# A change to a kernel

A Trainium2 kernel in raw Bass. Each change is traced through the code before it is run; then its result is given, and at the end why.

## The inputs

From the reference program:

~~~python
D_MODEL = 1024
BATCH = 1
SEQ = 512
DEPTH = 2
DEC_BATCH = 8
DEC_SEQ = 16
PAST_LEN = 512
CHUNK = 64
QBLOCK = 128
N_A = DEPTH // 2
N_B = DEPTH - N_A
H_A = 4
DK_A = D_MODEL // 2 // H_A
DV_A = D_MODEL // H_A
KD_A = H_A * DK_A
VD_A = H_A * DV_A
GATE_RANK = 16
GATE_TAU = 16.0
IN_A = 2 * KD_A + 2 * VD_A + GATE_RANK
H_B = 8
NOPE = 128
ROPE = 64
V_B = D_MODEL // H_B
VD_B = H_B * V_B
Q_LORA = 384
KV_LORA = 256
IN_B = Q_LORA + VD_B
ROPE_BASE = 10000.0
EPS = 1e-6
kernel_name = "yoco_gla_mla_streaming_step"
_drawn_inputs = setup_inputs
def setup_inputs(seed: int = 0) -> dict:
    key = jax.random.key(seed)
    ks = jax.random.split(key, 24)
    f32 = jnp.float32
    def w(k, shape, fan_in):
        return jax.random.normal(k, shape, f32) * (fan_in ** -0.5)
    def g(k, shape):
        return 1.0 + 0.05 * jax.random.normal(k, shape, f32)
    return {
        "x_prompt": jax.random.normal(ks[0], (BATCH, SEQ, D_MODEL), f32),
        "x_sample": jax.random.normal(ks[1], (DEC_BATCH, DEC_SEQ, D_MODEL), f32),
        "state_gla": jax.random.normal(ks[2], (N_A, DEC_BATCH, H_A, DK_A, DV_A), f32),
        "cache_ckv": jax.random.normal(ks[3], (DEC_BATCH, PAST_LEN, KV_LORA), f32),
        "cache_krope": jax.random.normal(ks[4], (DEC_BATCH, PAST_LEN, ROPE), f32),
        "a_norm_pre": g(ks[5], (N_A, D_MODEL)),
        "a_w_in": w(ks[6], (N_A, D_MODEL, IN_A), D_MODEL),
        "a_w_gate2": w(ks[7], (N_A, GATE_RANK, KD_A), GATE_RANK),
        "a_b_gate": 0.1 * jax.random.normal(ks[8], (N_A, KD_A), f32),
        "a_head_norm": g(ks[9], (N_A, VD_A)),
        "a_w_out": w(ks[10], (N_A, VD_A, D_MODEL), VD_A),
        "a_norm_post": g(ks[11], (N_A, D_MODEL)),
        "kv_norm": g(ks[12], (D_MODEL,)),
        "kv_w_down": w(ks[13], (D_MODEL, KV_LORA + ROPE), D_MODEL),
        "kv_latent_norm": g(ks[14], (KV_LORA,)),
        "kv_w_uk": w(ks[15], (KV_LORA, H_B * NOPE), KV_LORA),
        "kv_w_uv": w(ks[16], (KV_LORA, VD_B), KV_LORA),
        "b_norm_pre": g(ks[17], (N_B, D_MODEL)),
        "b_w_in": w(ks[18], (N_B, D_MODEL, IN_B), D_MODEL),
        "b_q_norm": g(ks[19], (N_B, Q_LORA)),
        "b_w_uq": w(ks[20], (N_B, Q_LORA, H_B * (NOPE + ROPE)), Q_LORA),
        "b_w_out": w(ks[21], (N_B, VD_B, D_MODEL), VD_B),
        "b_norm_post": g(ks[22], (N_B, D_MODEL)),
    }
def setup_inputs(seed=0):
    import zlib
    import numpy as np
    out = dict(_drawn_inputs(seed))
    spreads = {}
    factors = {}
    for name, (base, spread) in spreads.items():
        noise = np.random.default_rng([zlib.crc32(name.encode()), seed]).standard_normal(out[name].shape)
        drawn = base * np.exp(spread * noise) if base else spread * noise
        out[name] = __import__('jax').numpy.asarray(drawn.astype(out[name].dtype))
    for name, factor in factors.items():
        out[name] = (out[name] * factor).astype(out[name].dtype)
    return out
~~~

## The kernel

This version passes the check below. Parts that the changes do not touch are left out, as marked.

~~~python
import concourse.bass as bass
from concourse import mybir
from contextlib import ExitStack
P = 128
D = 1024
KD = D // P
SEQ = 512
SB, SL = 8, 16
PAST = 512
NP = SEQ // P
NT = NP + 1
TOK = NT * P
HALF = TOK // 2
HA, DK, DV = 4, 128, 256
RANK = 16
HB, NOPE, ROPE, VB = 8, 128, 64, 128
RH = ROPE // 2
QL, KL = 384, 256
KQ, KC = QL // P, KL // P
EPS = 1e-6
NEG = -float(2 ** 120)
SCALE = (NOPE + ROPE) ** -0.5
PIECE = 1024
NSTAGE = 3
NBANK = 4
def columns(sizes):
    out, at = {}, 0
    for name, n in sizes:
        out[name] = (at, at + n)
        at += n
    return out, at
CONST, NCONST = columns((("ident", P), ("mask_p", P), ("mask_s", P), ("member", SB), ("cos", NT * RH), ("sin", NT * RH)))
CONST_R, NCONST_R = columns((("cum_p", P + 2), ("cum_s", P + 2), ("early", P), ("late", P), ("ones", P), ("others", 2 * P)))
def slabs():
    def halves(w, base, gain):
        return [[(w, k, k + 4, base, 256, gain)] for k in (0, 4)]
    def nope(h):
        return ("b_w_uq", 0, KQ, h * (NOPE + ROPE), NOPE, "b_q_norm"), ("kv_w_uk", 0, KC, h * NOPE, NOPE, None)
    out = {"glr": [[("a_w_in", 0, KD, 2 * HA * DK + 2 * HA * DV, RANK, "a_norm_pre")]]}
    for h in range(HA):
        qk = [[("a_w_in", 0, KD, h * DK, DK, "a_norm_pre")], [("a_w_in", 0, KD, (HA + h) * DK, DK, "a_norm_pre")]]
        v, g = (halves("a_w_in", base + h * DV, "a_norm_pre") for base in (2 * HA * DK, 2 * HA * DK + HA * DV))
        for name, x in ((("v", h), v), (("qk", h), qk), (("g", h), g)) if h == 0 else ((("qk", h), qk), (("v", h), v), (("g", h), g)):
            out[name] = x
    for s in range(4):
        out["wo", "A", s] = halves("a_w_out", s * 256, "a_head_norm")
    out["kvc"] = halves("kv_w_down", 0, "kv_norm")
    out["kvr"] = [[("kv_w_down", 0, KD, KL, ROPE, "kv_norm")]]
    out["ql0"] = halves("b_w_in", 0, "b_norm_pre")
    out["ql1"] = [[("b_w_in", 0, KD, 256, 128, "b_norm_pre")]]
    gb = {("gb", s): halves("b_w_in", QL + s * 256, "b_norm_pre") for s in range(4)}
    uqr = [[("uq_rope", 0, KQ, h * ROPE, 4 * ROPE, "b_q_norm")] for h in (0, 4)]
    pre = {("pre", p): [list(nope(2 * p + i)) for i in range(2)] for p in range(HB // 2)}
    for name in (("gb", 3), ("gb", 2), "uqr", ("pre", 0), ("gb", 1), ("pre", 1), ("gb", 0), ("pre", 2), ("pre", 3)):
        out[name] = uqr if name == "uqr" else gb.get(name) or pre[name]
    for h in range(HB):
        out["hd", h] = [[*nope(h), ("kv_w_uv", h % 2, h % 2 + 1, (h // 2) * 2 * VB, 2 * VB, None)]]
    out["uv"] = [[("kv_w_uv", k, k + 1, 0, HB * VB, None)] for k in range(KC)]
    for s in range(4):
        out["wo", "B", s] = halves("b_w_out", s * 256, None)
    return out
SLABS = slabs()
SLAB_NO = {name: n for n, name in enumerate(SLABS)}
PIECES = [(name, j) for name, pieces in SLABS.items() for j in range(len(pieces))]
PIECE_NO = {p: n for n, p in enumerate(PIECES)}
SLAB_NAMES = list(SLABS)
def stage_counts():
    count, out = [0] * NSTAGE, []
    for n, (name, j) in enumerate(PIECES):
        for w, k0, k1, *_ in SLABS[name][j]:
            count[n % NSTAGE] += 16 * (k1 - k0 if w == "uq_rope" else 1)
        out.append(count[n % NSTAGE])
    return out
STAGE_COUNT = stage_counts()
def steps():
    out = []
    def load(name):
        out.extend(("piece", name, j) for j in range(len(SLABS[name])))
# ... lines 79 to 94 left out
        last = h + 1 == HA
# ... lines 96 to 118 left out
def project_out(out, load, ph):
# ... lines 120 to 124 left out
    for t in range(NT + 2):
# ... lines 126 to 129 left out
        if ph == "A" and 0 <= t - 1 < NT:
            out += [("rx", t - 1)]
        if t < NT:
            out += [("r", ph, t), ("keep", t) if ph == "A" else ("oy", t)]
        if ph == "A" and t == NT - 1:
            load("kvc")
            load("kvr")
def latent_layer(out, load):
    out += [("lc",), ("lcs",)]
    load("ql0")
    out += [("lr",)]
    load("ql1")
    out += [("cn",), ("och",), ("qa",), ("qas",)]
    load(("gb", 3))
    out += [("qb",), ("qs",)]
    load(("gb", 2))
    out += [("gb", 3, 0), ("cT", 0), ("cT", 1), ("gb", 3, 1), ("cT", 2), ("cT", 3), ("cT", 4)]
    load("uqr")
    out += [("gb", 2, 0)] + [("qT", t) for t in range(NT)] + [("gb", 2, 1)]
    load(("pre", 0))
    out += [("qr", 0), ("qr", 1), ("qrT", 0), ("qr", 2), ("qrT", 1), ("qr", 3), ("qrT", 2), ("qr", 4)]
    load(("gb", 1))
    out += [("qns", 0), ("wt", 0), ("qrT", 3)]
    load(("pre", 1))
    out += [("gb", 1, 0), ("qrT", 4), ("qabs", 0), ("gb", 1, 1)]
    load(("gb", 0))
    out += [("qns", 1), ("wt", 1)]
    load(("pre", 2))
    out += [("gb", 0, 0), ("qabs", 1), ("gb", 0, 1)]
    load(("pre", 3))
    out += [("qns", 2), ("wt", 2)]
    load(("hd", 0))
    out += [("ldc", 0), ("ldc", 1), ("qabs", 2), ("qns", 3), ("wt", 3)]
    load(("hd", 1))
    out += [("ct", 0), ("cr", 0), ("qn", 0), ("kh", 0), ("vh", 0), ("qabs", 3)]
    for h in range(HB):
        more = h + 1 < HB
        out += [("S", h, 0), ("S", h, 1), ("ss", h), ("cs", h), ("N", h, 0), ("N", h, 1)]
        if h:
            out += [("cx", h - 1)]
        if more:
            out += [("qn", h + 1)]
        out += [("T", h, 0), ("T", h, 1), ("st", h)]
        if more:
            out += [("kh", h + 1)]
            load(("hd", h + 2) if h + 2 < HB else "uv")
        out += [("sv", h)] if not more else []
        out += [("O", h), ("Oh", h)]
        if more:
            out += [("ct", h + 1), ("cr", h + 1)]
            if h + 2 < HB:
                out += [("ldc", h + 2)]
            if h % 2:
                out += [("vh", h // 2 + 1)]
            out += [("sv", h)]
    out += [("cx", SB - 1), ("ldk",)]
    load(("wo", "B", 0))
    out += [("so",), ("soh",)]
    load(("wo", "B", 1))
PARTS = {
    "const": ("act",), "piece": ("sp", "pool", "act", "dve"), "lds": ("sp",), "sts": ("sp",), "stp": ("sp",), "ldr": ("sp",),
    "och": ("sp",), "ldc": ("sp",), "oy": ("sp",), "keep": ("sp",), "ldk": ("sp",), "yt": ("pe", "act"), "qns": ("pe", "act", "dve"), "xn": ("act", "pool", "dve"), "xT": ("pe", "act", "dve"), "glr": ("pe", "act"),
    "z": ("pe", "dve", "act"), "ln": ("act",), "lg": ("dve",), "c": ("pe", "act"), "e": ("act",),
    "q": ("pe", "dve", "act"), "k": ("pe", "dve", "act"), "qlo": ("dve",), "klo": ("dve",),
    "v": ("pe", "act", "dve"), "vs": ("pe", "act", "dve"), "kT": ("pe", "act", "dve"), "sc": ("pe", "dve", "act"),
    "sclo": ("dve",), "gt": ("pe", "act", "dve"), "gts": ("pe", "act", "dve"), "U": ("pe", "dve", "act"),
    "Slo": ("dve",), "os": ("pe", "act", "pool", "dve"), "o": ("pe", "act", "pool", "dve"), "Us": ("pe", "dve"),
    "oT": ("pe", "act", "dve"), "y": ("pe", "act", "dve"), "ys": ("pe", "act", "dve"), "r": ("pool", "dve", "act"),
    "rx": ("pool", "dve"), "lc": ("pe", "act", "pool", "dve"), "lcs": ("pe", "act", "pool", "dve"), "lr": ("pe", "dve"),
    "cn": ("act", "dve"), "cT": ("pe", "act", "dve"), "qa": ("pe", "act", "dve"), "qas": ("pe", "act", "dve"),
    "qb": ("pe", "act", "dve"), "qs": ("pool", "dve"), "gb": ("pe", "act", "dve"),
    "qT": ("pe", "act", "dve"), "qr": ("pe", "dve"), "qrT": ("pe", "act", "dve"), "qn": ("pe", "act", "dve"),
    "wt": ("pe", "act"), "N": ("dve",), "Oh": ("act", "dve"), "cx": ("pe", "act", "dve"), "soh": ("act", "dve"), "kh": ("pe", "act", "dve"), "vh": ("pe", "act", "dve"), "qabs": ("pe", "act", "dve"),
    "S": ("pe", "dve", "act"), "T": ("pe", "act", "dve"), "O": ("pe", "dve"), "ct": ("pe", "act", "dve"),
    "cr": ("pe", "act", "dve"), "ss": ("pe", "dve", "act"), "cs": ("pool",),
    "st": ("pe", "act", "dve"), "sv": ("pe", "dve"), "so": ("pe", "dve"),
}
def parts(step):
    if step[0] == "piece" and not any(w[5] for w in SLABS[step[1]][step[2]]):
        return ("sp", "act", "dve")
    return PARTS[step[0]]
LAST_READER = {k: [e for e in p if e in ("act", "dve")][-1] for k, p in PARTS.items() if "pe" in p}
LAST_READER.update({k: "dve" for k in ("q", "k", "sc", "U")})
LAST_READER["S"] = LAST_READER["ss"] = LAST_READER["z"] = "act"
STEPS = steps()
assert len(set(STEPS)) == len(STEPS)
def count_parts():
    at = {e: {} for e in ("pe", "act", "dve", "pool")}
    for s in STEPS:
        for e in at.keys() & set(parts(s)):
            at[e][s] = len(at[e]) + 1
    return at
AT = count_parts()
def read_out(step):
    return ("dve", "r", *step[1:]) if step[0] == "yt" else (LAST_READER[step[0]], *step)
BANKED = [s for s in STEPS if "pe" in PARTS[s[0]]]
BANK_NO = {s: n for n, s in enumerate(BANKED)}
USERS = {"glr": ("glr",), "kvc": ("lcs",), "kvr": ("lr",), "ql0": ("qas",), "ql1": ("qb",), "uqr": ("qr", NT - 1), "uv": ("so",)}
for _h in range(HA):
    USERS["qk", _h], USERS["v", _h], USERS["g", _h] = ("k", _h), ("vs", _h), ("gts", _h)
for _ph in "AB":
    for _s in range(4):
        USERS["wo", _ph, _s] = ("ys", _ph, _s) if _s < 2 else ("yt", _ph, NT - 1)
for _s in range(4):
    USERS["gb", _s], USERS["pre", _s] = ("gb", _s, 1), ("wt", _s)
for _h in range(HB):
    USERS["hd", _h] = ("kh", _h) if _h % 2 else ("vh", _h // 2)
STAT = {}
# ... lines 238 to 242 left out
NSTAT = max(b for _, b in STAT.values())
UNITS = ((3, 0), (2, 1))
KEY_UNITS = ((0, 3), (1, 2))
def program(nc, dram, outs):
    fp32, fp32r = mybir.dt.float32, mybir.dt.float32r
    ALU, ACT, AX = mybir.AluOpType, mybir.ActivationFunctionType, mybir.AxisListType
    MUL, ADD, SUB = ALU.mult, ALU.add, ALU.subtract
    (y_prompt, y_sample, st_prompt, st_sample, ckv_prompt, krope_prompt, ckv_sample, krope_sample) = outs
    kept = nc.dram_tensor("kept_rows", (P, NT, D), fp32, kind="Internal").ap()
    w_dram = {n: dram[n].rearrange("(k p) n -> p k n", p=P) for n in
              ("kv_w_down", "kv_w_uk", "kv_w_uv")}
    for n in ("a_w_in", "a_w_out", "b_w_in", "b_w_uq", "b_w_out"):
        w_dram[n] = dram[n][0].rearrange("(k p) n -> p k n", p=P)
    uq_rope = w_dram["b_w_uq"].rearrange("p k (h n) -> p k h n", n=NOPE + ROPE)
    ctx = ExitStack()
    with ctx:
        def sem(name):
            return ctx.enter_context(nc.semaphore(name))
        place = [-(-nc.sbuf_base // 64) * 64]
        def sb(name, shape, dt=fp32):
            size = 4
            for n in shape[1:]:
                size *= n
            at = place[0]
            place[0] += -(-size // 32) * 32
            assert place[0] <= nc.sbuf_usable_end, (name, place[0])
            return nc.alloc_sbuf_tensor_at(name, shape, dt, offset=at)
        def pair(name, shape):
            return sb(name + "_hi", shape, fp32r), sb(name + "_lo", shape, fp32r)
        def raw(ap):
            return ap.bitcast(fp32)
        def over(ap, n):
            return ap.unsqueeze(2).to_broadcast([ap.shape[0], ap.shape[1], n])
        def times(ap, n):
            return ap.unsqueeze(1).to_broadcast([ap.shape[0], n, ap.shape[1]])
        stage = [sb(f"stage{i}", [P, PIECE]) for i in range(NSTAGE)]
        slab_at = [place[0] + 8 * PIECE * i for i in range(4)]
# ... lines 280 to 282 left out
        gain = {n: sb("gain_" + n, [P, k]) for n, k in
                (("a_norm_pre", KD), ("a_head_norm", KD), ("kv_norm", KD), ("b_norm_pre", KD), ("b_q_norm", KQ))}
# ... lines 285 to 289 left out
        junk = sb("junk", [P, D])
# ... lines 291 to 295 left out
        hat = pair("hat", [P, KD, TOK])
# ... lines 297 to 316 left out
        place[0] = z_at
# ... lines 318 to 320 left out
        place[0] = phase_at
# ... lines 322 to 332 left out
        krn = sb("krn", [P, NT, ROPE])
        thb = sb("thb", [P, 2 * TOK])
# ... lines 335 to 337 left out
        qln = flat_rows[:, 0:NT * QL].rearrange("p (t n) -> p t n", n=QL)
        gateT = flat_rows.rearrange("p (h n) -> p h n", n=TOK)
        place[0] = rows_at
        oT_lo = sb("oT_lo", [P, HB, TOK], fp32r)
        place[0] = qlT_at
        y_rows = sb("y_rows", [P, NT, D])
        place[0] = qS_at
# ... lines 345 to 347 left out
        place[0] = qS_s_at
        oS_s = sb("oS_s", [P, HB, P], fp32r)
        place[0] = temp_at
        qrn, rtmp = sb("qrn", [P, HB * ROPE]), sb("rtmp", [P, HB * ROPE])
        place[0] = temp_at
        pT = [pair(f"pT{i}", [P, TOK]) for i in range(2)]
        prob = [sb(f"prob{i}", [P, NT, P]) for i in range(2)]
        place[0] = hat_at
# ... lines 356 to 358 left out
        cn = pair("cn", [P, PAST // P, KL])
# ... lines 360 to 362 left out
        sprob = sb("sprob", [P, NT, P])
        ctxn = sb("ctxn", [P, KL])
        assert place[0] <= phase_at
        place[0] = hat_at
        xB = sb("xB", [P, NT, D])
        place[0] = slab_at[2] + 4 * PIECE
        vN_hi = sb("vN_hi", [P, NP, 2 * VB], fp32r)
        place[0] = slab_at[3] + 4 * PIECE
        vN_lo = sb("vN_lo", [P, NP, 2 * VB], fp32r)
        vN = (vN_hi, vN_lo)
        craw = []
        for i in range(2):
            place[0] = slab_at[i] + 4 * PIECE
            craw.append(sb(f"craw{i}", [P, PAST // P, KL]))
        place[0] = gate_at
        kraw = [sb(f"kraw{i}", [P, PAST // P, ROPE]) for i in range(2)]
        pb = [ctx.enter_context(nc.psum_tensor(f"bank{i}", [P, 2, 512], fp32)) for i in range(NBANK)]
        flat = [b[:, :, :].rearrange("p a n -> p (a n)") for b in pb]
        def cst(name, p=P):
            a, b = CONST[name]
            return const[0:p, a:b]
        def cst_r(name, p=P):
            a, b = CONST_R[name]
            return const_r[0:p, a:b]
        ident = cst("ident")
        def rotary_to(t, p):
            return qS[p, :, t * P:(t + 1) * P] if t < NP else qS_s[p, :, :, :].rearrange("p b h n -> p h b n")
        def rotary_from(row, t):
            v = row[0:ROPE, :].rearrange("p (h n) -> p h n", n=P)
            return v if t < NP else v.rearrange("p h (b n) -> p h b n", n=SL)
        def by_stream(x, h):
            return x.rearrange("p k b (h n) -> p k b h n", n=SL)[:, :, :, h, :]
        def S1(name, src=None, t=None):
            a, b = STAT[name]
            src = stat if src is None else src
            return src[:, a:b] if t is None else src[:, a + t:a + t + 1]
# ... lines 399 to 401 left out
        stage_in = [sem(f"stage{i}_in") for i in range(NSTAGE)]
# ... lines 403 to 406 left out
        def after(eng, who, *step):
            eng.wait_ge(done[who], AT[who][step])
        def before_bank(eng, step):
            n = BANK_NO[step]
            if n >= NBANK:
                after(eng, *read_out(BANKED[n - NBANK]))
            return pb[n % NBANK], flat[n % NBANK]
        def banks(step):
            n = BANK_NO[step] % NBANK
            return pb[n], flat[n]
        def weights(name):
            return slab[SLAB_NO[name] % 2]
        def used(name, j):
            return sum((w[2] - w[1]) * w[4] for w in SLABS[name][j])
        block = ctx.enter_context(nc.Block())
        @block.sync
        def _(sp):
            def load_piece(name, j):
                n = PIECE_NO[name, j]
                if n >= NSTAGE:
                    after(sp, "dve", "piece", *PIECES[n - NSTAGE])
                at = 0
                for w, k0, k1, c0, nc_, _g in SLABS[name][j]:
                    size = (k1 - k0) * nc_
                    if w == "uq_rope":
                        h0 = c0 // ROPE
                        for k in range(k0, k1):
                            sp.dma_start(stage[n % NSTAGE][:, at + k * nc_:at + (k + 1) * nc_].rearrange("p (h n) -> p h n", n=ROPE),
                                         uq_rope[:, k, h0:h0 + 4, NOPE:NOPE + ROPE]).then_inc(stage_in[n % NSTAGE], 16)
                    else:
                        sp.dma_start(stage[n % NSTAGE][:, at:at + size].rearrange("p (k n) -> p k n", n=nc_),
                                     w_dram[w][:, k0:k1, c0:c0 + nc_]).then_inc(stage_in[n % NSTAGE], 16)
                    at += size
            def load_x(t):
                sp.dma_start(rows[:, t, :], dram["x_prompt"][0, t * P:(t + 1) * P, :] if t < NP
                             else dram["x_sample"].rearrange("b l d -> (b l) d")).then_inc(x_in[t], 16)
# ... lines 443 to 445 left out
            sp.dma_start(const_raw[:, :], dram["const_r"]).then_inc(consts_in, 16)
            for n, g in gain.items():
                sp.dma_start(g[:, :], dram[n]).then_inc(gains_in, 16)
            load_piece(*PIECES[0])
# ... lines 450 to 453 left out
            sp.dma_start(post[:, :], dram["a_norm_post"].to_broadcast([P, D])).then_inc(post_in, 16)
            sp.dma_start(lat_gain[:, :], dram["kv_latent_norm"].unsqueeze(0).to_broadcast([P, KL])).then_inc(post_in, 16)
            for name, j in PIECES[1:2]:
                load_piece(name, j)
            for step in STEPS:
# ... lines 459 to 492 left out
                    sp.dma_start(xB[:, :, :], kept).then_inc(rest_in, 16)
                elif kind == "och":
                    after(sp, "dve", "lcs")
                    after(sp, "dve", "lr")
                    after(sp, "dve", "r", "A", NT - 1)
                    sp.dma_start(post[:, :], dram["b_norm_post"].to_broadcast([P, D])).then_inc(post_in, 16)
                    sp.dma_start(ckv_prompt[0].rearrange("(t p) n -> p t n", p=P), ckvn[:, 0:NP, :]).then_inc(latent_out, 16)
                    sp.dma_start(ckv_sample.rearrange("b l n -> (b l) n"), ckvn[:, NP, :]).then_inc(latent_out, 16)
                    sp.dma_start(krope_prompt[0].rearrange("(t p) n -> p t n", p=P), krn[:, 0:NP, :]).then_inc(latent_out, 16)
                    sp.dma_start(krope_sample.rearrange("b l n -> (b l) n"), krn[:, NP, :]).then_inc(latent_out, 16)
                elif kind == "ldc":
                    b = step[1]
                    if b < 2:
# ... lines 506 to 521 left out
        def _(pool):
            own = [0]
            def link(ins):
                own[0] += 1
                ins.then_inc(pool_own, 1)
                pool.wait_ge(pool_own, own[0])
            def rms(name, width, count, factor=1.0):
                s, r = S1(name), S1(name, stat2)
                link(pool.tensor_scalar(r, s, 1.0 / width, EPS, MUL, ADD))
                if factor == 1.0:
                    return pool.tensor_tensor(r, r, minus_half[:, 0:count], ALU.pow)
                link(pool.tensor_tensor(r, r, minus_half[:, 0:count], ALU.pow))
                return pool.tensor_scalar(r, r, factor, None, MUL)
            pool.memset(q_own[:, :, :], 0.0).then_inc(own_set, 1)
            pool.memset(glrT[:, :], 1.0).then_inc(ones_set, 1)
            link(pool.memset(minus_half[:, :], -0.5))
            pool.wait_ge(gains_in, 16 * len(gain))
            for step in STEPS:
                if "pool" not in parts(step):
                    continue
                kind = step[0]
                if kind == "piece":
                    _, name, j = step
                    n = PIECE_NO[name, j]
                    pool.wait_ge(stage_in[n % NSTAGE], STAGE_COUNT[n])
                    at = 0
                    for w, k0, k1, c0, cols, g in SLABS[name][j]:
                        if g:
                            v = stage[n % NSTAGE][:, at:at + (k1 - k0) * cols].rearrange("p (k n) -> p k n", n=cols)
                            last = pool.tensor_tensor(v, v, over(gain[g][:, k0:k1], cols), MUL)
                        at += (k1 - k0) * cols
                elif kind == "xn":
                    after(pool, "act", *step)
                    last = rms(("x", step[1]), D, 1)
# ... lines 556 to 578 left out
                elif kind == "rx":
                    after(pool, "act", "r", "A", step[1])
                    last = rms(("x1", step[1]), D, 1)
                elif kind in ("lc", "lcs"):
                    after(pool, "act", *step)
                    a, _b = STAT["lat",]
                    a, m = (a, NP) if kind == "lc" else (a + NP, 1)
                    s, r = stat[:, a:a + m], stat2[:, a:a + m]
                    link(pool.tensor_scalar(r, s, 1.0 / KL, EPS, MUL, ADD))
                    last = pool.tensor_tensor(r, r, minus_half[:, 0:m], ALU.pow)
                elif kind == "qs":
                    after(pool, "act", "qb")
                    s, r = S1(("qa",)), S1(("qa",), stat2)
                    link(pool.tensor_tensor(r, s, S1(("qb",)), ADD))
                    link(pool.tensor_scalar(r, r, 1.0 / QL, EPS, MUL, ADD))
                    last = pool.tensor_tensor(r, r, minus_half[:, 0:NT], ALU.pow)
                last.then_inc(done["pool"], 1)
                pool.wait_ge(done["pool"], AT["pool"][step])
        @block.scalar
        def _(act):
            def copy(out, in_):
                return act.activation(out, in_, ACT.Copy)
            act.wait_ge(consts_in, 32)
            for step in STEPS:
# ... lines 603 to 611 left out
                elif kind == "piece":
                    _, name, j = step
                    n = PIECE_NO[name, j]
                    if who == "sp":
                        act.wait_ge(stage_in[n % NSTAGE], STAGE_COUNT[n])
                    if name == "uv":
                        after(act, "pe", "cr", SB - 1)
# ... lines 619 to 703 left out
                elif kind == "cT":
                    t = step[1]
                    c = slice(t * P, (t + 1) * P)
                    copy(cT[0][:, :, c], bank[:, 0, 0:KL].rearrange("p (k n) -> p k n", n=P))
                    copy(krS[0:ROPE, c], bank[0:ROPE, 1, 0:P])
                    last = copy(krS[ROPE:P, c], bank[0:ROPE, 1, 0:P])
                elif kind in ("qa", "qas", "qb"):
                    m = QL - 256 if kind == "qb" else 256
                    for i, t in enumerate({"qa": range(NP), "qas": [NP], "qb": range(NT)}[kind]):
                        last = act.activation(junk[:, i * m:(i + 1) * m], row[:, i * m:(i + 1) * m], ACT.Square,
                                              accum_out=S1(("qb" if kind == "qb" else "qa",), t=t))
                elif kind == "qT":
                    t = step[1]
                    last = copy(qlT[0][:, :, t * P:(t + 1) * P], bank[:, 0, 0:QL].rearrange("p (k n) -> p k n", n=P))
                elif kind == "gb":
                    _, s, j = step
                    if s != 3:
                        after(act, "dve", "gb", s + 1, j)
                    last = act.activation(thb[:, j * TOK:(j + 1) * TOK].rearrange("p (a n) -> p a n", a=2), bank[:, :, 0:HALF], ACT.Tanh, scale=0.5)
                elif kind == "qrT":
                    t = step[1]
                    if t == 0:
                        act.wait_ge(kept_out, 16 * NT)
                    last = copy(rotary_to(t, slice(0, ROPE)), rotary_from(row, t))
                elif kind == "qn":
                    last = copy(qN[0][:, :], bank[:, 0, :])
                elif kind == "qns":
# ... lines 731 to 771 left out
        def _(dve):
            own = [0]
            def link(ins):
                own[0] += 1
                ins.then_inc(dve_own, 1)
                dve.wait_ge(dve_own, own[0])
            def tt(out, a, b, op):
                return dve.tensor_tensor(out, a, b, op)
            def low(lo, full, hi):
                return dve.tensor_tensor(lo, full, raw(hi), SUB)
            def rotate(out, src, tables, scratch):
                cos, sin = tables
                m = src.shape[1]
                t1, t2 = (scratch[:, i * m * RH:(i + 1) * m * RH].rearrange("p (m n) -> p m n", n=RH) for i in range(2))
                a, b = src[:, :, 0:RH], src[:, :, RH:ROPE]
                tt(t1, a, cos, MUL)
                link(tt(t2, b, sin, MUL))
                link(tt(out[:, :, 0:RH], t1, t2, SUB))
                tt(t1, b, cos, MUL)
                link(tt(t2, a, sin, MUL))
                return tt(out[:, :, RH:ROPE], t1, t2, ADD)
            dve.wait_ge(consts_in, 32)
            for step in STEPS:
# ... lines 795 to 907 left out
                elif kind == "rx":
                    t = step[1]
                    last = dve.tensor_scalar(rows[:, t, :], x1[:, t, :], S1(("x1", t), stat2), None, MUL)
                elif kind in ("lc", "lcs"):
                    dve.wait_ge(state_out, 16 * HA)
                    dve.wait_ge(final_out, 16 * HA)
                    for i, t in enumerate(range(NP) if kind == "lc" else [NP]):
                        last = dve.scalar_tensor_tensor(ckvn[:, t, :], row[:, i * KL:(i + 1) * KL], S1(("lat",), stat2, t), lat_gain[:, :], MUL, MUL)
                elif kind == "lr":
                    v = bank[:, 0, 0:NT * ROPE].rearrange("p (t n) -> p t n", n=ROPE)
                    last = rotate(krn[:, :, :], v, [cst(n).rearrange("p (t n) -> p t n", n=RH) for n in ("cos", "sin")],
                                  thb)
                elif kind == "cn":
                    last = low(cn_s[1][:, :], ckvn[:, NP, :], cn_s[0][:, :])
                elif kind == "cT":
                    t = step[1]
                    c = slice(t * P, (t + 1) * P)
                    low(cT[1][:, :, c], bank[:, 0, 0:KL].rearrange("p (k n) -> p k n", n=P), cT[0][:, :, c])
                    last = low(krL[:, c], bank[0:ROPE, 1, 0:P], krS[0:ROPE, c])
                elif kind in ("qa", "qas", "qb"):
                    c = slice(256, QL) if kind == "qb" else slice(0, 256)
                    m = c.stop - c.start
                    t = {"qa": slice(0, NP), "qas": slice(NP, NT), "qb": slice(0, NT)}[kind]
                    n = t.stop - t.start
                    last = dve.tensor_copy(qln[:, t, c], row[:, 0:n * m].rearrange("p (t n) -> p t n", n=m))
                elif kind == "qs":
                    for t in range(NT):
                        last = dve.tensor_scalar(qln[:, t, :], qln[:, t, :], S1(("qa",), stat2, t), None, MUL)
                elif kind == "qT":
                    t = step[1]
                    c = slice(t * P, (t + 1) * P)
                    last = low(qlT[1][:, :, c], bank[:, 0, 0:QL].rearrange("p (k n) -> p k n", n=P), qlT[0][:, :, c])
                elif kind == "gb":
                    _, s, j = step
# ... lines 942 to 974 left out
                    last = dve.tensor_scalar(S1(("S", h, u), stat2), S1(("S", h, u)), -SCALE, None, MUL)
# ... lines 976 to 1017 left out
        def _(pe):
            def mm3(out, a, b, first, last):
                pe.matmul(out, a[0], b[0], start=first, stop=False)
                pe.matmul(out, a[0], b[1], start=False, stop=False)
                return pe.matmul(out, a[1], b[0], start=False, stop=last)
            def cut(pair_, *idx):
                return tuple(x[idx] for x in pair_)
            A_ = slice(None)
            def natural(row, name, tiles, cols, kts, src):
                w = [x[:, 0:kts * cols].rearrange("p (k n) -> p k n", n=cols) for x in weights(name)]
                for i, t in enumerate(tiles):
                    for k in range(kts):
                        last = mm3(row[:, i * cols:(i + 1) * cols], cut(src, A_, k, slice(t * P, (t + 1) * P)) if src else outT(k, t),
                                   cut(w, A_, k), k == 0, k == kts - 1)
                return last
            def outT(k, t):
                return qS[:, k, t * P:(t + 1) * P] if t < NP else oS_s[:, k, :], oT_lo[:, k, t * P:(t + 1) * P]
            def ready(name):
                after(pe, "dve", "piece", name, len(SLABS[name]) - 1)
            for step in STEPS:
                if "pe" not in parts(step):
                    continue
                kind = step[0]
# ... lines 1041 to 1126 left out
                elif kind == "yt":
                    _, ph, t = step
                    for i, s in enumerate((2, 3)):
                        ready(("wo", ph, s))
                        last = natural(bank[:, 0, i * 256:(i + 1) * 256], ("wo", ph, s), [t], 256, KD, hat if ph == "A" else None)
                elif kind in ("lc", "lcs"):
                    ready("kvc")
                    after(pe, "dve", "xT", "B", NT - 1)
                    last = natural(row, "kvc", range(NP) if kind == "lc" else [NP], KL, KD, hat)
                elif kind == "lr":
                    ready("kvr")
                    last = natural(row, "kvr", range(NT), ROPE, KD, hat)
                elif kind == "cT":
                    t = step[1]
                    after(pe, "dve", "lr")
                    for c in range(KC):
                        pe.transpose(bank[:, 0, c * P:(c + 1) * P], ckvn[:, t, c * P:(c + 1) * P], ident)
                    last = pe.transpose(bank[0:ROPE, 1, 0:P], krn[:, t, :], ident)
                elif kind in ("qa", "qas"):
                    ready("ql0")
                    last = natural(row, "ql0", range(NP) if kind == "qa" else [NP], 256, KD, hat)
                elif kind == "qb":
                    ready("ql1")
                    last = natural(row, "ql1", range(NT), QL - 256, KD, hat)
                elif kind == "qT":
                    t = step[1]
                    after(pe, "dve", "qs")
                    for k in range(KQ):
                        last = pe.transpose(bank[:, 0, k * P:(k + 1) * P], qln[:, t, k * P:(k + 1) * P], ident)
                elif kind == "gb":
                    _, s, j = step
                    ready(("gb", s))
# ... lines 1159 to 1286 left out
_INS = ["x_prompt", "x_sample", "state_gla", "cache_ckv", "cache_krope", "a_norm_pre", "a_w_in", "a_w_gate2", "a_b_gate",
        "a_head_norm", "a_w_out", "a_norm_post", "kv_norm", "kv_w_down", "kv_latent_norm", "kv_w_uk", "kv_w_uv",
        "b_norm_pre", "b_w_in", "b_q_norm", "b_w_uq", "b_w_out", "b_norm_post"]
_GAINS = ["a_norm_pre", "a_head_norm", "kv_norm", "b_norm_pre", "b_q_norm"]
_OUTS = [(1, SEQ, D), (SB, SL, D), (1, 1, HA, DK, DV), (1, SB, HA, DK, DV), (1, SEQ, KL), (1, SEQ, ROPE), (SB, SL, KL), (SB, SL, ROPE)]
# ... lines 1292 to 1294 left out
    before = (i[:, None] <= i[None, :]).astype(np.float32)
# ... lines 1296 to 1306 left out
    row = np.ones((P, 1), np.float32)
# ... lines 1308 to 1312 left out
def kernel(**inputs):
# ... lines 1314 to 1323 left out
    for name, a in data.items():
        arrays[f"in_{name}_dram"] = a
        dram[name] = nc.dram_tensor(f"in_{name}_dram", a.shape, _mybir.dt.from_np(a.dtype), kind="ExternalInput").ap()
    outs = [nc.dram_tensor(f"out_{i}_dram", shape, _mybir.dt.float32, kind="ExternalOutput").ap() for i, shape in enumerate(_OUTS)]
# ... lines 1328 to 1331 left out
~~~

## The check

Each version is built for the chip and then run in the instruction-level simulator with its race detector on. The run must end, and the outputs must be finite and agree with the reference within bounds. A version can fail by a data race, a semaphore race, a deadlock, NaN or inf, wrong values, a read of memory that it has not written, or a refusal by the build. The simulator fills memory that was never written with NaN and refuses most reads of bytes that still belong to an earlier tile. The race detector takes semaphore waits and drains, with what follows from them, as order. Queue order serves between TensorE's matmuls and transposes, except in the row-tile case below; on another engine it does not order a compute instruction's write after an earlier compute instruction's read, whatever the distance. It also counts as data races, when nothing orders them, two engines on one PSUM bank and 32-partition quadrant, reads included; two matmuls from different row tiles of one tiling mode into one bank and quadrant; and two Pool instructions in which different Q7 cores both read or both write the same 16 partitions, the cores being counted from each operand's start partition. A wait on an engine's compute instruction covers its earlier compute instructions. Most reads of SBUF or PSUM bytes last written under another tensor's name are refused, padding included.

## Change 1, to the kernel above

~~~diff
--- before.py
+++ after.py
@@ -45,13 +45,12 @@
     for s in range(4):
         out["wo", "A", s] = halves("a_w_out", s * 256, "a_head_norm")
     out["kvc"] = halves("kv_w_down", 0, "kv_norm")
-    out["kvr"] = [[("kv_w_down", 0, KD, KL, ROPE, "kv_norm")]]
     out["ql0"] = halves("b_w_in", 0, "b_norm_pre")
-    out["ql1"] = [[("b_w_in", 0, KD, 256, 128, "b_norm_pre")]]
+    out["kq"] = [[("kv_w_down", k, k + 4, KL, ROPE, "kv_norm"), ("b_w_in", k, k + 4, 256, QL - 256, "b_norm_pre")] for k in (0, 4)]
     gb = {("gb", s): halves("b_w_in", QL + s * 256, "b_norm_pre") for s in range(4)}
     uqr = [[("uq_rope", 0, KQ, h * ROPE, 4 * ROPE, "b_q_norm")] for h in (0, 4)]
     pre = {("pre", p): [list(nope(2 * p + i)) for i in range(2)] for p in range(HB // 2)}
-    for name in (("gb", 3), ("gb", 2), "uqr", ("pre", 0), ("gb", 1), ("pre", 1), ("gb", 0), ("pre", 2), ("pre", 3)):
+    for name in (("gb", 3), ("gb", 2), "uqr", ("gb", 1), ("pre", 0), ("pre", 1), ("gb", 0), ("pre", 2), ("pre", 3)):
         out[name] = uqr if name == "uqr" else gb.get(name) or pre[name]
     for h in range(HB):
         out["hd", h] = [[*nope(h), ("kv_w_uv", h % 2, h % 2 + 1, (h // 2) * 2 * VB, 2 * VB, None)]]
@@ -133,54 +132,54 @@
             out += [("r", ph, t), ("keep", t) if ph == "A" else ("oy", t)]
         if ph == "A" and t == NT - 1:
             load("kvc")
-            load("kvr")
 def latent_layer(out, load):
     out += [("lc",), ("lcs",)]
     load("ql0")
-    out += [("lr",)]
-    load("ql1")
-    out += [("cn",), ("och",), ("qa",), ("qas",)]
+    load("kq")
+    out += [("qa",), ("qas",)]
     load(("gb", 3))
-    out += [("qb",), ("qs",)]
+    out += [("kq",), ("kqs",), ("cn",), ("och",), ("qs",)]
     load(("gb", 2))
     out += [("gb", 3, 0), ("cT", 0), ("cT", 1), ("gb", 3, 1), ("cT", 2), ("cT", 3), ("cT", 4)]
     load("uqr")
     out += [("gb", 2, 0)] + [("qT", t) for t in range(NT)] + [("gb", 2, 1)]
+    load(("gb", 1))
+    out += [("qr", 0), ("qr", 1), ("qrT", 0), ("qr", 2), ("gb", 1, 0), ("qrT", 1), ("qr", 3), ("qrT", 2), ("qr", 4)]
     load(("pre", 0))
-    out += [("qr", 0), ("qr", 1), ("qrT", 0), ("qr", 2), ("qrT", 1), ("qr", 3), ("qrT", 2), ("qr", 4)]
-    load(("gb", 1))
-    out += [("qns", 0), ("wt", 0), ("qrT", 3)]
+    out += [("gb", 1, 1), ("qrT", 3), ("qns", 0), ("wt", 0)]
     load(("pre", 1))
-    out += [("gb", 1, 0), ("qrT", 4), ("qabs", 0), ("gb", 1, 1)]
     load(("gb", 0))
-    out += [("qns", 1), ("wt", 1)]
+    out += [("qrT", 4), ("qabs", 0), ("qns", 1), ("wt", 1)]
     load(("pre", 2))
-    out += [("gb", 0, 0), ("qabs", 1), ("gb", 0, 1)]
+    out += [("gb", 0, 0), ("qabs", 1), ("qns", 2), ("wt", 2), ("ldc", 0), ("ldc", 1), ("gb", 0, 1)]
     load(("pre", 3))
-    out += [("qns", 2), ("wt", 2)]
     load(("hd", 0))
-    out += [("ldc", 0), ("ldc", 1), ("qabs", 2), ("qns", 3), ("wt", 3)]
+    out += [("qabs", 2), ("ct", 0), ("cr", 0), ("qns", 3), ("wt", 3)]
     load(("hd", 1))
-    out += [("ct", 0), ("cr", 0), ("qn", 0), ("kh", 0), ("vh", 0), ("qabs", 3)]
+    out += [("qn", 0), ("kh", 0), ("qabs", 3)]
     for h in range(HB):
         more = h + 1 < HB
         out += [("S", h, 0), ("S", h, 1), ("ss", h), ("cs", h), ("N", h, 0), ("N", h, 1)]
         if h:
             out += [("cx", h - 1)]
+        else:
+            out += [("vh", 0)]
         if more:
-            out += [("qn", h + 1)]
+            out += [("qn", h + 1), ("kh", h + 1)]
         out += [("T", h, 0), ("T", h, 1), ("st", h)]
-        if more:
-            out += [("kh", h + 1)]
-            load(("hd", h + 2) if h + 2 < HB else "uv")
-        out += [("sv", h)] if not more else []
-        out += [("O", h), ("Oh", h)]
         if more:
             out += [("ct", h + 1), ("cr", h + 1)]
             if h + 2 < HB:
                 out += [("ldc", h + 2)]
+        else:
+            out += [("sv", h)]
+            load("uv")
+        out += [("O", h), ("Oh", h)]
+        if h + 2 < HB:
+            load(("hd", h + 2))
             if h % 2:
                 out += [("vh", h // 2 + 1)]
+        if more:
             out += [("sv", h)]
     out += [("cx", SB - 1), ("ldk",)]
     load(("wo", "B", 0))
@@ -195,9 +194,9 @@
     "sclo": ("dve",), "gt": ("pe", "act", "dve"), "gts": ("pe", "act", "dve"), "U": ("pe", "dve", "act"),
     "Slo": ("dve",), "os": ("pe", "act", "pool", "dve"), "o": ("pe", "act", "pool", "dve"), "Us": ("pe", "dve"),
     "oT": ("pe", "act", "dve"), "y": ("pe", "act", "dve"), "ys": ("pe", "act", "dve"), "r": ("pool", "dve", "act"),
-    "rx": ("pool", "dve"), "lc": ("pe", "act", "pool", "dve"), "lcs": ("pe", "act", "pool", "dve"), "lr": ("pe", "dve"),
+    "rx": ("pool", "dve"), "lc": ("pe", "act", "pool", "dve"), "lcs": ("pe", "act", "pool", "dve"),
     "cn": ("act", "dve"), "cT": ("pe", "act", "dve"), "qa": ("pe", "act", "dve"), "qas": ("pe", "act", "dve"),
-    "qb": ("pe", "act", "dve"), "qs": ("pool", "dve"), "gb": ("pe", "act", "dve"),
+    "kq": ("pe", "act", "dve"), "kqs": ("pe", "act", "dve"), "qs": ("pool", "dve"), "gb": ("pe", "act", "dve"),
     "qT": ("pe", "act", "dve"), "qr": ("pe", "dve"), "qrT": ("pe", "act", "dve"), "qn": ("pe", "act", "dve"),
     "wt": ("pe", "act"), "N": ("dve",), "Oh": ("act", "dve"), "cx": ("pe", "act", "dve"), "soh": ("act", "dve"), "kh": ("pe", "act", "dve"), "vh": ("pe", "act", "dve"), "qabs": ("pe", "act", "dve"),
     "S": ("pe", "dve", "act"), "T": ("pe", "act", "dve"), "O": ("pe", "dve"), "ct": ("pe", "act", "dve"),
@@ -224,7 +223,7 @@
     return ("dve", "r", *step[1:]) if step[0] == "yt" else (LAST_READER[step[0]], *step)
 BANKED = [s for s in STEPS if "pe" in PARTS[s[0]]]
 BANK_NO = {s: n for n, s in enumerate(BANKED)}
-USERS = {"glr": ("glr",), "kvc": ("lcs",), "kvr": ("lr",), "ql0": ("qas",), "ql1": ("qb",), "uqr": ("qr", NT - 1), "uv": ("so",)}
+USERS = {"glr": ("glr",), "kvc": ("lcs",), "ql0": ("qas",), "kq": ("kqs",), "uqr": ("qr", NT - 1), "uv": ("so",)}
 for _h in range(HA):
     USERS["qk", _h], USERS["v", _h], USERS["g", _h] = ("k", _h), ("vs", _h), ("gts", _h)
 for _ph in "AB":
@@ -416,6 +415,15 @@
             return pb[n], flat[n]
         def weights(name):
             return slab[SLAB_NO[name] % 2]
+        def spot(n, i):
+            name, j = PIECES[n]
+            _w, k0, k1, _c0, cols, _g = SLABS[name][j][i]
+            if name == "kq":
+                wide = sum(w[4] for w in SLABS[name][j])
+                at = sum(w[4] for w in SLABS[name][j][:i])
+                return stage[n % NSTAGE][:, 0:(k1 - k0) * wide].rearrange("p (k n) -> p k n", n=wide)[:, :, at:at + cols]
+            at = sum((w[2] - w[1]) * w[4] for w in SLABS[name][j][:i])
+            return stage[n % NSTAGE][:, at:at + (k1 - k0) * cols].rearrange("p (k n) -> p k n", n=cols)
         def used(name, j):
             return sum((w[2] - w[1]) * w[4] for w in SLABS[name][j])
         block = ctx.enter_context(nc.Block())
@@ -425,18 +433,15 @@
                 n = PIECE_NO[name, j]
                 if n >= NSTAGE:
                     after(sp, "dve", "piece", *PIECES[n - NSTAGE])
-                at = 0
-                for w, k0, k1, c0, nc_, _g in SLABS[name][j]:
-                    size = (k1 - k0) * nc_
+                for i, (w, k0, k1, c0, cols, _g) in enumerate(SLABS[name][j]):
+                    to = spot(n, i)
                     if w == "uq_rope":
                         h0 = c0 // ROPE
                         for k in range(k0, k1):
-                            sp.dma_start(stage[n % NSTAGE][:, at + k * nc_:at + (k + 1) * nc_].rearrange("p (h n) -> p h n", n=ROPE),
+                            sp.dma_start(to[:, k, :].rearrange("p (h n) -> p h n", n=ROPE),
                                          uq_rope[:, k, h0:h0 + 4, NOPE:NOPE + ROPE]).then_inc(stage_in[n % NSTAGE], 16)
                     else:
-                        sp.dma_start(stage[n % NSTAGE][:, at:at + size].rearrange("p (k n) -> p k n", n=nc_),
-                                     w_dram[w][:, k0:k1, c0:c0 + nc_]).then_inc(stage_in[n % NSTAGE], 16)
-                    at += size
+                        sp.dma_start(to, w_dram[w][:, k0:k1, c0:c0 + cols]).then_inc(stage_in[n % NSTAGE], 16)
             def load_x(t):
                 sp.dma_start(rows[:, t, :], dram["x_prompt"][0, t * P:(t + 1) * P, :] if t < NP
                              else dram["x_sample"].rearrange("b l d -> (b l) d")).then_inc(x_in[t], 16)
@@ -493,7 +498,7 @@
                     sp.dma_start(xB[:, :, :], kept).then_inc(rest_in, 16)
                 elif kind == "och":
                     after(sp, "dve", "lcs")
-                    after(sp, "dve", "lr")
+                    after(sp, "dve", "kqs")
                     after(sp, "dve", "r", "A", NT - 1)
                     sp.dma_start(post[:, :], dram["b_norm_post"].to_broadcast([P, D])).then_inc(post_in, 16)
                     sp.dma_start(ckv_prompt[0].rearrange("(t p) n -> p t n", p=P), ckvn[:, 0:NP, :]).then_inc(latent_out, 16)
@@ -544,12 +549,9 @@
                     _, name, j = step
                     n = PIECE_NO[name, j]
                     pool.wait_ge(stage_in[n % NSTAGE], STAGE_COUNT[n])
-                    at = 0
-                    for w, k0, k1, c0, cols, g in SLABS[name][j]:
+                    for i, (w, k0, k1, c0, cols, g) in enumerate(SLABS[name][j]):
                         if g:
-                            v = stage[n % NSTAGE][:, at:at + (k1 - k0) * cols].rearrange("p (k n) -> p k n", n=cols)
-                            last = pool.tensor_tensor(v, v, over(gain[g][:, k0:k1], cols), MUL)
-                        at += (k1 - k0) * cols
+                            last = pool.tensor_tensor(spot(n, i), spot(n, i), over(gain[g][:, k0:k1], cols), MUL)
                 elif kind == "xn":
                     after(pool, "act", *step)
                     last = rms(("x", step[1]), D, 1)
@@ -587,7 +589,7 @@
                     link(pool.tensor_scalar(r, s, 1.0 / KL, EPS, MUL, ADD))
                     last = pool.tensor_tensor(r, r, minus_half[:, 0:m], ALU.pow)
                 elif kind == "qs":
-                    after(pool, "act", "qb")
+                    after(pool, "act", "kqs")
                     s, r = S1(("qa",)), S1(("qa",), stat2)
                     link(pool.tensor_tensor(r, s, S1(("qb",)), ADD))
                     link(pool.tensor_scalar(r, r, 1.0 / QL, EPS, MUL, ADD))
@@ -707,18 +709,18 @@
                     copy(cT[0][:, :, c], bank[:, 0, 0:KL].rearrange("p (k n) -> p k n", n=P))
                     copy(krS[0:ROPE, c], bank[0:ROPE, 1, 0:P])
                     last = copy(krS[ROPE:P, c], bank[0:ROPE, 1, 0:P])
-                elif kind in ("qa", "qas", "qb"):
-                    m = QL - 256 if kind == "qb" else 256
-                    for i, t in enumerate({"qa": range(NP), "qas": [NP], "qb": range(NT)}[kind]):
-                        last = act.activation(junk[:, i * m:(i + 1) * m], row[:, i * m:(i + 1) * m], ACT.Square,
-                                              accum_out=S1(("qb" if kind == "qb" else "qa",), t=t))
+                elif kind in ("qa", "qas", "kq", "kqs"):
+                    a = ROPE if kind[0] == "k" else 0
+                    m = QL - 256 if kind[0] == "k" else 256
+                    for i, t in enumerate([NP] if kind[-1] == "s" else range(NP)):
+                        last = act.activation(junk[:, i * 256:i * 256 + m], row[:, i * 256 + a:i * 256 + a + m], ACT.Square,
+                                              accum_out=S1(("qb" if kind[0] == "k" else "qa",), t=t))
                 elif kind == "qT":
                     t = step[1]
                     last = copy(qlT[0][:, :, t * P:(t + 1) * P], bank[:, 0, 0:QL].rearrange("p (k n) -> p k n", n=P))
                 elif kind == "gb":
                     _, s, j = step
-                    if s != 3:
-                        after(act, "dve", "gb", s + 1, j)
+                    after(act, "dve", *(("gb", s + 1, j) if s < 3 else ("kqs",)))
                     last = act.activation(thb[:, j * TOK:(j + 1) * TOK].rearrange("p (a n) -> p a n", a=2), bank[:, :, 0:HALF], ACT.Tanh, scale=0.5)
                 elif kind == "qrT":
                     t = step[1]
@@ -913,10 +915,6 @@
                     dve.wait_ge(final_out, 16 * HA)
                     for i, t in enumerate(range(NP) if kind == "lc" else [NP]):
                         last = dve.scalar_tensor_tensor(ckvn[:, t, :], row[:, i * KL:(i + 1) * KL], S1(("lat",), stat2, t), lat_gain[:, :], MUL, MUL)
-                elif kind == "lr":
-                    v = bank[:, 0, 0:NT * ROPE].rearrange("p (t n) -> p t n", n=ROPE)
-                    last = rotate(krn[:, :, :], v, [cst(n).rearrange("p (t n) -> p t n", n=RH) for n in ("cos", "sin")],
-                                  thb)
                 elif kind == "cn":
                     last = low(cn_s[1][:, :], ckvn[:, NP, :], cn_s[0][:, :])
                 elif kind == "cT":
@@ -924,12 +922,16 @@
                     c = slice(t * P, (t + 1) * P)
                     low(cT[1][:, :, c], bank[:, 0, 0:KL].rearrange("p (k n) -> p k n", n=P), cT[0][:, :, c])
                     last = low(krL[:, c], bank[0:ROPE, 1, 0:P], krS[0:ROPE, c])
-                elif kind in ("qa", "qas", "qb"):
-                    c = slice(256, QL) if kind == "qb" else slice(0, 256)
-                    m = c.stop - c.start
-                    t = {"qa": slice(0, NP), "qas": slice(NP, NT), "qb": slice(0, NT)}[kind]
+                elif kind in ("qa", "qas", "kq", "kqs"):
+                    t = slice(NP, NT) if kind[-1] == "s" else slice(0, NP)
                     n = t.stop - t.start
-                    last = dve.tensor_copy(qln[:, t, c], row[:, 0:n * m].rearrange("p (t n) -> p t n", n=m))
+                    v = row[:, 0:n * 256].rearrange("p (t n) -> p t n", n=256)
+                    if kind[0] == "q":
+                        last = dve.tensor_copy(qln[:, t, 0:256], v)
+                    else:
+                        link(rotate(krn[:, t, :], v[:, :, 0:ROPE],
+                                    [cst(c).rearrange("p (t n) -> p t n", n=RH)[:, t, :] for c in ("cos", "sin")], thb))
+                        last = dve.tensor_copy(qln[:, t, 256:QL], v[:, :, ROPE:ROPE + QL - 256])
                 elif kind == "qs":
                     for t in range(NT):
                         last = dve.tensor_scalar(qln[:, t, :], qln[:, t, :], S1(("qa",), stat2, t), None, MUL)
@@ -1024,11 +1026,11 @@
                 return tuple(x[idx] for x in pair_)
             A_ = slice(None)
             def natural(row, name, tiles, cols, kts, src):
-                w = [x[:, 0:kts * cols].rearrange("p (k n) -> p k n", n=cols) for x in weights(name)]
+                w = [x[:, :].rearrange("p (j m) -> p j m", m=PIECE)[:, :, 0:4 * cols].rearrange("p j (k n) -> p j k n", n=cols) for x in weights(name)]
                 for i, t in enumerate(tiles):
                     for k in range(kts):
-                        last = mm3(row[:, i * cols:(i + 1) * cols], cut(src, A_, k, slice(t * P, (t + 1) * P)) if src else outT(k, t),
-                                   cut(w, A_, k), k == 0, k == kts - 1)
+                        last = mm3(row[:, i * 256:i * 256 + cols], cut(src, A_, k, slice(t * P, (t + 1) * P)) if src else outT(k, t),
+                                   cut(w, A_, k // 4, k % 4), k == 0, k == kts - 1)
                 return last
             def outT(k, t):
                 return qS[:, k, t * P:(t + 1) * P] if t < NP else oS_s[:, k, :], oT_lo[:, k, t * P:(t + 1) * P]
@@ -1133,21 +1135,18 @@
                     ready("kvc")
                     after(pe, "dve", "xT", "B", NT - 1)
                     last = natural(row, "kvc", range(NP) if kind == "lc" else [NP], KL, KD, hat)
-                elif kind == "lr":
-                    ready("kvr")
-                    last = natural(row, "kvr", range(NT), ROPE, KD, hat)
                 elif kind == "cT":
                     t = step[1]
-                    after(pe, "dve", "lr")
+                    after(pe, "dve", "kqs")
                     for c in range(KC):
                         pe.transpose(bank[:, 0, c * P:(c + 1) * P], ckvn[:, t, c * P:(c + 1) * P], ident)
                     last = pe.transpose(bank[0:ROPE, 1, 0:P], krn[:, t, :], ident)
                 elif kind in ("qa", "qas"):
                     ready("ql0")
                     last = natural(row, "ql0", range(NP) if kind == "qa" else [NP], 256, KD, hat)
-                elif kind == "qb":
-                    ready("ql1")
-                    last = natural(row, "ql1", range(NT), QL - 256, KD, hat)
+                elif kind in ("kq", "kqs"):
+                    ready("kq")
+                    last = natural(row, "kq", [NP] if kind == "kqs" else range(NP), ROPE + QL - 256, KD, hat)
                 elif kind == "qT":
                     t = step[1]
                     after(pe, "dve", "qs")
~~~

### Trace

1. Hunks in order.
 - `slabs`: `kvr` and `ql1` are replaced by one two-piece slab `kq` (two DMAs a piece), and `("gb", 1)` moves before `("pre", 0)`.
 - `project_out` and `latent_layer`: the loads and steps are reordered. `ldc` 0 and 1 move before `("gb", 0, 1)`, `ct`/`cr` 0 move before `wt` 3, `kh`, `ct` and `cr` move inside the head loop, and `uv` moves to h=7.
 - `PARTS` and `USERS`: `lr` and `qb` give way to `kq` and `kqs`.
 - `spot`: a new address function for stage pieces, used by SP and Pool.
 - SP `och`, Pool `qs`: their waits move to `kqs`.
 - ACT: squares for `kq`/`kqs`, and `gb` 3 waits for DVE `kqs` (`thb`).
 - DVE: `rotate` per stream inside `kq`/`kqs`.
 - PE: `natural` reads weights as [P, j, k, n] and writes outputs at stride 256; the new `kq`/`kqs`.

2. `spot` for `kq`: wide = 64 + 128 = 192, so a stage holds [P, 4, 192], 768 of 1024 floats. DMA 0 fills columns 0:64 of each k and DMA 1 fills 64:192, so no byte of 0:768 is left unwritten. `STAGE_COUNT` grows by 32 per piece and two DMAs of 16 are issued. For `uqr`, `to[:, k, :]` with k = 0..2 gives the old addresses. The Pool multiplies write disjoint columns from the same start partition, and the wait on the last covers the first. The suspicion of a partly filled stage closes on `at = sum(w[4] for w in SLABS[name][j][:i])`.

3. `natural`: for 256 columns, `0:4 * cols` is the whole 1024-float piece and k//4, k%4 name the old address. For `kq`, piece 0 gives k 0..3 at 0:768 and piece 1 gives k 4..7 at 1024:1792. The outputs for i = 0..3 start at 0, 256, 512 and 768 and are 192 wide, so none crosses column 512. Each group stops before the next one's start in the same bank, so a cleared written-bit, as the Trainium skill's PSUM page describes, harms no open group. The line that copies a piece into its slab is left out; the old halves view needs piece j at j * PIECE.

4. `kq` on DVE: `rotate` with m = 4 uses 256 floats of `thb`, and `link(rotate(...))` finishes before `kqs` reuses them. ACT's first `thb` write, `gb` 3, waits for `kqs`. `cT` also waits for `kqs`, so all of `krn` is written. Closed by `else ("kqs",)`.

5. Do the slab waits still go forward, so that no engine waits on a later step? New numbers: `glr` 0, heads 1-12, `wo` A 13-16, `kvc` 17, `ql0` 18, `kq` 19, `gb3` 20, `gb2` 21, `uqr` 22, `gb1` 23, `pre0` 24, `pre1` 25, `gb0` 26, `pre2` 27, `pre3` 28, `hd0`..`hd7` 29-36, `uv` 37, `wo` B 38-41. The user of slab n-2 precedes the load of n each time: `gb1` after `("gb", 2, 1)`, `pre1` after `("gb", 1, 1)`, `pre3` after `("gb", 0, 1)`, `hd1` after `("wt", 3)`, `hd2` at h=0 after `("vh", 0)`, `uv` after `("vh", 3)`. No cycle here.

6. The numbering shows something else: two slabs became one, so everything from `ql0` on changes parity, and `weights` takes `slab[SLAB_NO[name] % 2]`. Old numbers: `gb0` 27, `pre2` 28, `pre3` 29, `hd0` 30, `uv` 38. Other tensors lie on fixed slab bytes: `craw{i}` at `slab_at[i] + 4 * PIECE` for i = 0, 1, and `vN` at `slab_at[2]` and `slab_at[3]` plus `4 * PIECE`. `slab_at` steps by 8 * PIECE bytes, one 2048-float tensor. Each overlay is therefore the second half of a slab tensor.

7. Which slab does `craw` overlay? The defining lines are left out (280-282). In the old order `pre3` (29) was loaded before `ldc` 0 and read by `wt` 3 after it, so `craw` could not lie on the odd slab. The old even slab held `pre2` (28), finished by `wt` 2 just before `ldc`, then `hd0`, whose one piece has 384 + 256 + 256 = 896 floats and stays in the first half. The printed wait `if name == "uv": after(act, "pe", "cr", SB - 1)` also ties `uv`, then number 38, to `craw`. So `craw` is on slab 0 (hi and lo) and `vN` on slab 1.

8. New order around the first cache load: `("wt", 2), ("ldc", 0), ("ldc", 1), ("gb", 0, 1)`. `gb0` is now 26, on slab 0, with two pieces of 1024 floats that fill both halves. SP's `ldc` DMAs write 4 * 256 = 1024 floats over that second half, hi and lo. PE still has `("gb", 0, 1)` ahead, whose contraction over all eight k tiles needs both halves. Could `ldc` wait for that step? The waits under `if b < 2:` are left out and the diff does not change them. In the old order `gb0` sat on the other slab, so freeing `craw` needed only `wt` 2. No printed or added line orders `ldc` after PE's `("gb", 0, 1)`. A DMA write of `craw` beside PE's slab read is then unordered.

9. Does a hidden later wait save it? Then comes `load(("pre", 3))`, slab 28, again slab 0. Its second piece (640 floats) is written by ACT and DVE over `craw` bytes once `("gb", 0, 1)` is done. Nothing printed makes that wait for the cache DMA or for `ct` 0, and the only special wait printed is for `uv`. `("ct", 0)` reads `craw0` after `pre3` in step order, while `wt` 3, reading `pre3`, comes after `ct` 0. Both contents are needed at once in the same bytes. This conflict holds whatever the `ldc` wait is.

10. The tail: `uv` (37) now lands on slab 1, both halves. Its load at h=7 stands before `("O", 7)`, which uses the values of head 7 from `vN`. The `cr` wait guards the wrong slab. The reading lines of `O` are left out, so this stands as a second likely conflict.

11. Ranking. The `kq` packing, its strides and its waits hold. The parity flip puts `gb0` and then `pre3` under `craw`. The earliest meeting is SP's cache DMA against PE's `("gb", 0, 1)` reads, followed by ACT/DVE writes of `pre3` against the same DMA, all without a wait between them. A refused read under another tensor's name at `gb` 0 or `ct` 0 is the close alternative, because the same bytes change names. The forecast is a data race on the overlaid slab bytes.

Verdict before the run: it fails with a data race (chance of passing: 4 in 100).

### Result

The version failed with a data race.

~~~text
RaceCondition: Single-core race (core 0)
WRITE(craw0_152) without proper synchronization with prior op READ(slab0_hi_52) which is PE instruction #3297, but this WRITE is only synchronized with PE instructions through #3283. The current op is SDMA packets on HWDGE queue of SP (qSPDynamicHW) engines 0,1,2,3,4,5,6,7,8,9,10,11,12,13,14,15 (#111 on engine 0).
Prior Instruction I-7267 :  PE Matmult out=[dt.float32@bank0_set:[[1024, 128], [1, 320]]] in=[dt.float32r@hat_lo_72_set+2560:[[5120, 128], [1, 320]], dt.float32r@slab0_hi_52_set+1152:[[2048, 128], [1, 128]]] start_tensor_calc=False stop_tensor_calc=False tile_size=(128, 128) tile_position=(0, 0) 
Current Instruction I-348 :  SP DMACopy wait:S[tensor_done]>=128 out=[dt.float32@craw0_152_set:[[1024, 128], [256, 4], [1, 256]]] in=[dt.float32@in_cache_ckv_dram_set:[[256, 128], [32768, 4], [1, 256]]] queue=qSPDynamicHW mode=Copy oob_is_err=True cce_op=AluOpType.bypass single_packet=False ant_dge_precooked=True  update:S[cache0_in]+=16
~~~

## Trying a fix

Steps 6 to 8 found it: `craw0_152`, written by the DMA signalling `cache0_in`, meets PE #3297, the `("gb", 0, 1)` read of `slab0_hi_52` at 1152; the wait reaches only #3283. The overlays must follow the flipped parity: `craw` to slab 1, `vN` (step 10) to slab 0.

~~~diff
--- before.py
+++ after.py
@@ -365,12 +365,12 @@
         place[0] = hat_at
         xB = sb("xB", [P, NT, D])
-        place[0] = slab_at[2] + 4 * PIECE
+        place[0] = slab_at[0] + 4 * PIECE
         vN_hi = sb("vN_hi", [P, NP, 2 * VB], fp32r)
-        place[0] = slab_at[3] + 4 * PIECE
+        place[0] = slab_at[1] + 4 * PIECE
         vN_lo = sb("vN_lo", [P, NP, 2 * VB], fp32r)
         vN = (vN_hi, vN_lo)
         craw = []
         for i in range(2):
-            place[0] = slab_at[i] + 4 * PIECE
+            place[0] = slab_at[2 + i] + 4 * PIECE
             craw.append(sb(f"craw{i}", [P, PAST // P, KL]))
         place[0] = gate_at
~~~

With the overlays exchanged, `craw` shares bytes with `pre` 2, one-piece even heads and `uv`, which waits for `cr` 7; `vN` shares them with `pre` 3, odd heads and `wo` B 0. `gb` 0 is then clear of the cache DMA. Sizes and offsets stay equal, so no space is added. The risk is the hidden part of the reordering: `kraw` at `gate_at`, or an earlier `ct` 0, may meet a reader that the first race hid. Chance of passing: 80 in 100.

The patched version passed the check.

The run confirms that exchanging the overlays ends the race, and no second fault appeared; the patched version was not run on a chip. It cures the fault by address, adds no wait and keeps the whole change. That `slab_at[2]` and `slab_at[3]` belong to slab 1 was read around left-out lines. The indices stay fixed numbers, so a further renumbering could break them again. The `vN` lines were not tested alone. One sentence before the run is too wide: the heads share a slab with `craw` or `vN`, but no bytes, for each head's one piece has 896 floats and the overlays begin at float 1024.

## Why change 1 failed

The rule comes from the message: a write needs a wait that covers another engine's earlier read of its bytes.

Before the change, both numbering and order protected these lines: `gb0` was slab number 27 and lay on slab 1, away from `craw`, and `("gb", 0, 1)` stood before `("wt", 2)` and `("ldc", 0)`, so a wait for `wt` 2 covered it as well. The change put `gb0` on slab 0 and moved `("gb", 0, 1)` behind `("ldc", 0)`. On slab 0, `pre2` was number 28, and its user `("wt", 2)` stood before `("ldc", 0)`.

A chip would be harmed too: by the Trainium skill's overview page, engines run in parallel and only semaphores order them, so cache rows could replace gate weights before they are read.

The trace in hindsight. Step 8 decided it. Step 6 is false in "everything from `ql0` on changes parity": `pre0` is 24 before and after, and `gb1` goes from 25 to 23, both odd. `gb0`, `pre2` and `pre3` do flip, so the finding stands.

Steps 7 and 8 inferred `craw`'s slab and the reach of the `ldc` wait around left-out lines; the message bears out both for `craw0`.

Steps 9 and 10 name further conflicts, `pre3` over `craw` and `uv` over `vN`, which no run reached. The patched version has neither: `craw` shares slab 1 with `uv`, for which the `("cr", SB - 1)` wait serves, while `pre3` shares slab 0 with `vN`.

To carry over. When a change merges or reorders slabs whose buffer is picked by number modulo two, recompute each later slab's parity and check it against every tensor placed at a fixed offset inside those buffers, with the wait that frees those bytes; where the change moves a reader of the buffer, see whether that wait still covers it.
